# A change to a kernel

A Trainium2 kernel in raw Bass. Each change is traced through the code before it is run; then its result is given, and at the end why.

## The inputs

From the reference program:

~~~python
D_MODEL = 1024
BATCH = 1
SEQ = 256
DEPTH = 2
DN_HEADS = 8
DN_DK = 128
DN_DV = 128
DN_CONV = 4
DN_CHUNK = 64
SB_HEADS = 8
SB_DH = 64
SB_BLOCK = 128
D_FF = 3584
N_EXPERTS = 8
TOP_K = 2
MOE_BLOCK = 128
EPS = 1e-6
N_DENSE = (DEPTH + 1) // 2
N_MOE = DEPTH // 2
N_BRANCH = 2
DN_QK = DN_HEADS * DN_DK
DN_V = DN_HEADS * DN_DV
SB_W = SB_HEADS * SB_DH
_WIDTHS = (2 * DN_QK + DN_V, DN_V, DN_HEADS, DN_HEADS, SB_W, SB_W, SB_W, N_BRANCH * D_MODEL)
IN_COLS = sum(_WIDTHS)
SPLIT_AT = tuple(int(s) for s in np.cumsum(_WIDTHS)[:-1])
N_A_LAYERS = DEPTH // 2
N_B_LAYERS = DEPTH - N_A_LAYERS
D_FF_2 = 2816
RMS_EPS = 1e-6
S5_GROUP_CH = 16
S5_GROUPS = D_MODEL // S5_GROUP_CH
S5_STATE = 64
DT_MIN = 0.001
DT_MAX = 0.1
N_HEADS = 16
HEAD_DIM = D_MODEL // N_HEADS
N_KV_HEADS = 4
Q_PER_KV = N_HEADS // N_KV_HEADS
CMP_LEN = 32
CMP_STRIDE = 16
CMP_HIDDEN = 2 * HEAD_DIM
SEL_LEN = 64
SEL_TOPN = 8
WIN = 512
WIN_QB = 128
SEL_QB = 64
N_BRANCH_2 = 3
ATTN_SCALE = HEAD_DIM ** -0.5
def setup_inputs(seed=0):
    out = dict(first_inputs(seed))
    for name, value in second_inputs(seed + 1).items():
        if name != "x":
            out[name + "_2"] = value
    return out
def setup_inputs(seed=0):
    import zlib
    import numpy as np
    out = dict(_drawn_inputs(seed))
    spreads = {}
    factors = {'dn_out_norm': 4.417,
     'router_b': 4.964,
     'ffn1_norm_2': 4.886,
     'mix_norm_2': 6.028,
     'ffn2_norm_2': 5.365,
     's5_a_re_2': 64.0,
     's5_a_im_2': 2.705,
     's5_log_dt_2': 2.775,
     's5_b_re_2': 3.764,
     's5_b_im_2': 3.806,
     's5_c_re_2': 3.769,
     's5_c_im_2': 3.762,
     'kv_norm_2': 8.0,
     'k_norm_cmp_2': 36.566,
     'k_norm_slc_2': 8.0,
     'k_norm_win_2': 8.0,
     'cmp_pos_k_2': 8.0,
     'q_norm_2': 8.0,
     'cmp_pos_v_2': 8.0}
    for name, (base, spread) in spreads.items():
        noise = np.random.default_rng([zlib.crc32(name.encode()), seed]).standard_normal(out[name].shape)
        drawn = base * np.exp(spread * noise) if base else spread * noise
        out[name] = __import__('jax').numpy.asarray(drawn.astype(out[name].dtype))
    for name, factor in factors.items():
        out[name] = (out[name] * factor).astype(out[name].dtype)
    return out
~~~

## The kernel

This version passes the check below. Parts that the changes do not touch are left out, as marked.

~~~python
from contextlib import ExitStack
import concourse.bass as bass
from concourse import mybir
import numpy as np
F32 = mybir.dt.float32
U32 = mybir.dt.uint32
F32R = mybir.dt.float32r
ALU = mybir.AluOpType
ACT = mybir.ActivationFunctionType
AX = mybir.AxisListType.X
P = 128
TOK = 256
NT = TOK // P
D = 1024
KT = D // P
# ... lines 16 to 19 left out
EXPERTS = 8
BLK1 = FF1 // 256
# ... lines 22 to 24 left out
QH = 16
# ... lines 26 to 28 left out
RING = 6
UNIT = 2048
TWO_PI = 2 * np.pi
def columns(spec):
    at, out = 0, {}
    for name, width in spec:
        out[name] = at
        at += width
    out["width"] = at
    return out
CC = columns([("ident", 128), ("ones", 128), ("half_ones", 128), ("upper", 128), ("lower_strict", 128),
              ("key_after", 128), ("level0_lower", 128), ("level", 7 * 128), ("stick_mask", 384), ("iota", 8),
              ("cmp_add", NT * NCMP), ("cmp_mul", NT * NCMP), ("onehot", 511)])
PC = columns([("c", 8), ("ada_b", 96), ("norm_mix", 16), ("norm_ffn", 16), ("conv_w", 192), ("dn_out_norm", 2),
              ("dt_bias", 32), ("a_log", 32), ("final_norm", 8), ("router_b", 16), ("ffn1_norm", 16),
              ("mix_norm", 16), ("ffn2_norm", 16), ("s5_d", 8), ("kv_norm", 8), ("k_norm_cmp", 1),
# ... lines 45 to 55 stand in the diff
FINAL_NORM = 4
def program(nc, A):
    ctx = ExitStack()
    with ctx:
        def sb(name, cols, dt=F32):
            return ctx.enter_context(nc.sbuf_tensor(name, [P, cols], dt))
        sems = {}
        def sem(name):
            if name not in sems:
                sems[name] = ctx.enter_context(nc.semaphore(name))
            return sems[name]
        ATTENTION = dict(attn_vector=("kv_sq", "cmp_src", "kv_ms", "k_normed", "bias_tab", "kc_sq", "kc_ms", "q_sq", "q_ms", "cmp_arg", "cmp_p"),
                         attn_tensor=("kv_sum", "kv_vt", "bias_ps", "hid_ps", "cmp_ps", "kc_sum", "gate_logits", "q_sum", "cmp_logits", "cmp_pt"),
                         attn_scalar=("kv_rs", "hid", "kc_rs", "gate_exp", "q_rs", "cmp_exp"))
        def event(name):
            for group, names in ATTENTION.items():
                if name in names:
                    return sem(group), names.index(name) + 1
        def at(name, count, stage=0, total=None):
            return sem(name), stage * (TOTAL[name] if total is None else total) + count
        with ExitStack() as plain:
            ring = [plain.enter_context(nc.sbuf_tensor(f"ring{r}", [P, UNIT], F32)) for r in range(RING)]
        ring_low = [sb(f"ring_low{r}", UNIT, F32R) for r in range(RING)]
        X = sb("x", KT * TOK)
        CON = sb("constants", CC["width"])
        PAR = sb("parameters", PC["width"])
        WORK = 28160
        HB, FSB, FGB = WORK, WORK + 2048, WORK + 3072
        with nc.sbuf_tensor("before_gathered", [P, 8192], F32), nc.sbuf_tensor("gathered", [P, 8192], F32) as GATHERED:
            pass
        with nc.sbuf_tensor("big", [P, WORK], F32) as BIG, nc.sbuf_tensor("tail", [P, 4096], F32) as TAIL:
            pass
        PARTS = sb("parts", WORK, F32R)
        TAIL_PARTS = sb("tail_parts", 4096, F32R)
        H = TAIL[:, 0:KT * TOK]
        FS = TAIL[:, 2048:3072]
        FG = TAIL[:, 3072:4096]
        RS = sb("inverse_rms", TOK)
# ... lines 94 to 99 stand in the diff
        PS = ctx.enter_context(nc.psum_tensor("banks", [P, 8 * 512], F32))
        bank = [PS[:, b * 512:(b + 1) * 512] for b in range(8)]
        def view(t, off, dims, p0=0, pn=P):
            if t is BIG and off >= WORK:
                t, off = TAIL, off - WORK
            a = t if isinstance(t, bass.AP) else t[:, :]
            row = a.ap[0][0]
            return bass.AP(tensor=a.tensor, offset=a.offset + p0 * row + off, ap=[[row, pn]] + dims)
        def con(name, width=128, extra=0, p0=0, pn=P):
            return CON[p0:p0 + pn, CC[name] + extra:CC[name] + extra + width]
        def par(name, width, extra=0, p0=0, pn=P):
            return PAR[p0:p0 + pn, PC[name] + extra:PC[name] + extra + width]
        ident = con("ident")
        ones = con("ones")
        half_ones = con("half_ones")
        upper = con("upper")
        PROJ, CONV, SC = 0, 15360, 21504
        Z_, SBQ, SBK, SBV, GATES = 24 * TOK, 32 * TOK, 36 * TOK, 40 * TOK, 44 * TOK
        SLOT = dict(A=0, B=2048, C=4096, D=SC, E=SC + 2048, F=SC + 4096)
# ... lines 119 to 126 left out
        ACC = 0
# ... lines 128 to 136 left out
        def big(off, width, p0=0, pn=P):
            if off >= WORK:
                return TAIL[p0:p0 + pn, off - WORK:off - WORK + width]
            return BIG[p0:p0 + pn, off:off + width]
# ... lines 141 to 148 left out
        ROOM = ROOM_MIX = (SLOT["E"], SLOT["D"], SLOT["F"])
# ... lines 150 to 155 left out
        SPLITS, SPLIT_BLOCKS = {}, {}
        splits = blocks_before = 0
        for name, count in (("w_in0", 0), ("ffn", BLK1), ("w_in1", 0), ("ffn1_0", BLK2), ("ffn2_0", BLK2), ("ffn1_1", BLK2),
                            ("ffn2_1", BLK2)):
            SPLITS[name], SPLIT_BLOCKS[name] = splits, blocks_before
            splits += 3 * count if count else PROJECTIONS
            blocks_before += count
        INPUTS = {name: i for i, name in enumerate(SPLITS)}
# ... lines 164 to 167 left out
        MOE = UN["moe"]
        XHL = ((22528, 23552), (26624, WORK))
        XSLOT = (XW, XW + UNIT, XW + 2 * UNIT, SEL)
        def w1_at(b):
            return 3 * b - 1 if b else 0
        def w2_at(b):
            return 3 * b + 4 if b + 1 < BLK1 else 3 * BLK1 - 1
        def slot_at(q):
            return XSLOT[q % 4]
        def loop_rounds(blocks):
# ... lines 178 to 183 stand in the diff
            ins.then_inc(sem(name), 1)
            eng.wait_ge(sem(name), steps[name])
        stage_no = {}
        def stage_end(eng, who):
            stage_no[who] = stage_no.get(who, 0) + 1
            eng.drain().then_inc(sem("stage_done"), 1)
            eng.wait_ge(sem("stage_done"), 4 * stage_no[who])
        stage = ctx.enter_context(nc.Block())
        @stage.sync
        def _(sp):
            sp.dma_start(PAR[:, :], A["par"]).then_inc(sem("inputs"), 16)
            sp.dma_start(CON[:, :], A["con"]).then_inc(sem("inputs"), 16)
# ... lines 196 to 214 stand in the diff
                    q = 2 + 3 * (BLK1 * e + b)
                    here = MOE + 3 * BLK1 * e
                    if e + 1 < EXPERTS or b + 1 < BLK1:
                        nxt = here + w1_at(b + 1) if b + 1 < BLK1 else here + 3 * BLK1
                        pair_half(q, i, nxt, 0)
                        pair_half(q + 1, i, nxt, 1)
                    else:
# ... lines 222 to 228 stand in the diff
                expert_units(i, 0)
                expert_units(i, 1)
            expert_units(0, EXPERTS - 2)
            expert_units(0, EXPERTS - 1)
            rest = MOE + 3 * BLK1 * EXPERTS
# ... lines 234 to 248 stand in the diff
            sp.wait_ge(sem("stored"), 64)
        @stage.tensor
        def _(pe):
            def arrived(n, more=0):
                pe.wait_ge(sem(f"loaded{n % RING}"), more * 16 + 16 * (n // RING + 1))
            def tile(n, k):
                return ring[n % RING][:, k * P:(k + 1) * P]
            def cols_unit(n, dst, kt=KT, tiles=2, src=H, rounds=0, width=TOK, src_off=0, normed=None):
                arrived(n, rounds)
                for t in range(tiles):
                    for k in range(kt):
                        if normed is not None and t == 0:
                            pe.wait_ge(*at("normed", k + 1, normed))
                        mm = pe.matmul(dst(t), tile(n, k * tiles + t),
                                       src[:, src_off + k * width:src_off + (k + 1) * width],
                                       start=(k == 0), stop=(k == kt - 1))
                mm.then_inc(sem("unit_done"), 1)
            def half(b, t):
                return bank[b][:, t * TOK:(t + 1) * TOK]
            def norm(i, b):
                for t in range(KT):
                    if t % 2 == 0:
# ... lines 271 to 287 stand in the diff
                return pe.matmul(o, low, in_high, start=False, stop=stop, **kw)
            def cols_split(n, dst, room, first=None):
                for t in range(2):
                    for k in range(KT):
                        if first is not None and t == 0 and k % 2 == 0:
                            pe.wait_ge(*at("h_low", k // 2 + 1, INPUTS[first]))
                        c = (k * 2 + t) * P
                        mm = product(dst(t), parts(w_high(room, n) + c, P), ring_low[n % RING][:, c:c + P],
                                     parts(h_high(room) + k * TOK, TOK), parts(HB + k * TOK, TOK), k == 0, k == KT - 1)
                mm.then_inc(sem("unit_done"), 1)
            def project(l):
                for k in range(KT):
                    pe.wait_ge(*at("normed", k + 1, 2 * l))
                    for n in range(NT):
                        mm = pe.matmul(bank[6][:, n * 16:n * 16 + 16], H[:, k * TOK + n * P:k * TOK + (n + 1) * P],
                                       par("w_ba", 16, l * 128 + k * 16), start=(k == 0 and n == 0), stop=(k == KT - 1),
# ... lines 304 to 306 left out
                with pe.Fori(0, PROJECTIONS // RING) as i:
                    for u in range(RING):
                        pe.wait_ge(sem("evac"), l * 30 + i * RING + u + 1)
                        pe.wait_ge(sem("w_low"), i * RING + (SPLITS[f"w_in{l}"] + u + 1))
# ... lines 311 to 313 left out
            def delta(l):
# ... lines 315 to 325 left out
                pe.matmul(bank[4][:, 16:32], ones, SM[:, 64:80], start=True, stop=True).then_inc(sem("cum"), 1)
# ... lines 327 to 443 left out
            def down(n, par2, first=False, rounds=0):
# ... lines 445 to 450 left out
                mm.then_inc(sem("unit_done"), 1)
            def slots_up(i, q, k_half, block, xh, xl):
# ... lines 453 to 460 left out
                mm.then_inc(sem("unit_done"), 1)
            def slots_down(i, q, block, b, acc):
# ... lines 463 to 472 left out
                mm.then_inc(sem("unit_done"), 1)
# ... lines 474 to 504 left out
            def dense_up(i, q, block):
# ... lines 506 to 513 left out
                mm.then_inc(sem("unit_done"), 2)
# ... lines 515 to 533 left out
            def ffn_split(name, blocks, base, room):
                n, sp0, b0 = UN[name], SPLITS[name], SPLIT_BLOCKS[name]
                def step(p, i=0):
                    which, b = unit_role(p)
                    if p == 3 * blocks - 1:
                        which, b = 2, blocks - 1
                    elif which == 2 and p > 4:
                        b = b - 1
                    r = (n + p) % RING
                    pe.wait_ge(sem("w_low"), i * RING + (sp0 + p + 1))
                    if which < 2:
                        if b > 1:
                            pe.wait_ge(sem("gated"), i * 2 + (base + b - 1))
                        cols_split(n + p, lambda t: half(2 * (b % 2) + which, t), room, name if p == 0 else None)
                    else:
                        pe.wait_ge(sem("g_low"), i * 2 + (b0 + b + 1))
                        def out(o, f):
                            c = (f * KT + o) * P
                            g = (b % 2) * 512 + f * TOK
                            return product(half(4 + o // 2, o % 2), parts(w_high(room, n + p) + c, P),
# ... lines 554 to 559 stand in the diff
                                if o % 2 and o < KT - 1:
                                    mm.then_inc(sem("bank_out"), 1)
                        else:
                            for f in range(2):
                                for o in range(KT):
                                    mm = out(o, f)
                        mm.then_inc(sem("unit_done"), 1)
                for p in range(5):
                    step(p)
                with pe.Fori(0, loop_rounds(blocks)) as i:
                    for p in range(5, 11):
                        step(p, i)
# ... lines 572 to 582 stand in the diff
                combine(l)
                norm(2 * l + 1, 7)
                if l == 0:
                    ffn_split("ffn", BLK1, 0, ROOM)
# ... lines 587 to 593 left out
                for n in range(NT):
                    for k in range(KT):
                        mm = pe.matmul(bank[0][:, n * 8:n * 8 + 8], H[:, k * TOK + n * P:k * TOK + (n + 1) * P],
                                       par("router_w", 8, k * 8), start=(k == 0), stop=(k == KT - 1))
# ... lines 598 to 605 left out
                pe.matmul(bank[5][:, 128:256], ones, upper, start=True, stop=True).then_inc(sem("places"), 1)
# ... lines 607 to 793 left out
        def _(ve):
            def lk(ins):
                link(ve, "vector_step", ins)
            def tt(out, a, b, op):
                return ve.tensor_tensor(out, a, b, op)
            def norm_v(i, scale_off, shift, dst=None, split=None, room=ROOM):
                dst = H if dst is None else dst
                def h_low(c):
# ... lines 802 to 804 left out
                    tt(parts(HB + c * 512, 512), H[:, c * 512:(c + 1) * 512], parts(h_high(room) + c * 512, 512).bitcast(F32),
                       ALU.subtract).then_inc(sem("h_low"), 1)
                if split is not None:
                    w_low(UN[split], SPLITS[split] + 1, room)
                if i in SUMMED:
                    ve.wait_ge(*at("norm_rs", 1, SUMMED.index(i)))
                for t in range(KT):
                    w = NSC[:, t:t + 1] if scale_off is None else par(scale_off[0], 1, scale_off[1] + t)
                    ve.scalar_tensor_tensor(dst[:, t * TOK:(t + 1) * TOK], X[:, t * TOK:(t + 1) * TOK], w, RS[:, :],
# ... lines 814 to 816 left out
                if split is not None:
                    h_low(3)
                    w_low(UN[split] + 1, SPLITS[split] + 2, room)
            def w_low(n, count, room, i=0):
                ve.wait_ge(sem("w_high"), i * RING + count)
# ... lines 822 to 828 stand in the diff
                    g = (b % 2) * 512
                    if which == 1:
                        ve.wait_ge(sem("silu"), i * 2 + (base + b + 1))
                        ve.wait_ge(sem("unit_done"), i * RING + (n + p + 1))
                        tt(FG[:, g:g + 512], FS[:, g:g + 512], bank[2 * (b % 2) + 1][:, :], ALU.mult)\
                            .then_inc(sem("gated"), 1)
                    if p + 2 < 3 * blocks:
                        w_low(n + p + 2, sp0 + p + 3, room, i)
                    if which == 1:
# ... lines 838 to 843 stand in the diff
                    for p in range(5, 11):
                        step(p, i)
                for p in range(5 + 6 * loop_rounds(blocks), 3 * blocks - 1):
                    step(p)
            def slots_low(i, q):
                ve.wait_ge(sem("x_high"), i * 84 + (q + 1))
                r = (MOE + q) % RING
                tt(ring_low[r][:, :], ring[r][:, :], parts(slot_at(q), UNIT).bitcast(F32), ALU.subtract).then_inc(sem("x_low"), 1)
            def slots_in_low(i, e):
                ve.wait_ge(sem("xh_high"), i * 2 + (e + 1))
                xh, xl = XHL[e % 2]
                tt(parts(xl, 1024), GATHERED[:, bass.ds(i * 2048 + e * 1024, 1024)], parts(xh, 1024).bitcast(F32), ALU.subtract)\
                    .then_inc(sem("xh_low"), 1)
            def slots_gate(i, q, block):
                g = block % 2 * 512
                ve.wait_ge(sem("silu"), i * 28 + (BLK1 + block + 1))
                ve.wait_ge(sem("unit_done"), i * 84 + (MOE + q + 1))
                tt(FG[:, g:g + TOK], FS[:, g:g + TOK], bank[block % 2][:, TOK:2 * TOK], ALU.mult).then_inc(sem("gated"), 1)
            def slots_expert_v(i, e):
# ... lines 863 to 881 left out
                ve.wait_ge(sem("unit_done"), i * 84 + (MOE + last + 1))
# ... lines 883 to 896 left out
            def dense_gate(i, q, block):
                g = block % 2 * 512
                ve.wait_ge(sem("silu"), i * 28 + (BLK1 + block + 1))
                ve.wait_ge(sem("unit_done"), i * 84 + (MOE + q + 1))
                tt(FG[:, g:g + 512], FS[:, g:g + 512], bank[2 * (block % 2) + 1][:, :], ALU.mult).then_inc(sem("gated"), 1)
            def dense_expert_v(i, e):
# ... lines 903 to 907 left out
                ve.wait_ge(sem("unit_done"), i * 84 + (MOE + last + 1))
# ... lines 909 to 916 left out
            def experts_dense_v():
                ve.memset(GATHERED[:, :], 0.0)
                dense_gate(0, 1, 0)
                with ve.Fori(0, EXPERTS // 2 - 1) as i:
# ... lines 921 to 925 left out
            ve.wait_ge(sem("c_act"), 1)
            def weigh(u, done, rounds):
                ve.wait_ge(sem(f"loaded{u}"), rounds * 16 + 16 * (done // RING + 1))
                if not (isinstance(rounds, int) and done < 2):
                    ve.wait_ge(sem("unit_done"), rounds * RING + (done - 1))
                for k in range(KT):
# ... lines 932 to 948 stand in the diff
                    ve.wait_ge(*at("bank_out", b + 1, stage))
                else:
                    ve.wait_ge(sem("unit_done"), UN[name] + 3 * blocks)
            def mod(l, part, t=0, w=8):
                return MOD[:, l * 48 + part * 8 + t:l * 48 + part * 8 + t + w]
            for l in range(LAYERS):
                lk(ve.scalar_tensor_tensor(NSC[:, :], mod(l, 1), 1.0, par("norm_mix", 8, l * 8), ALU.add, ALU.mult))
                name = f"w_in{l}"
                norm_v(norms, None, True, split=name, room=ROOM_MIX)
# ... lines 958 to 963 stand in the diff
                    else:
                        ve.wait_ge(sem("conv_tap"), i * 4 + (l * 12 + j))
                    for t in range(KT):
                        x0 = i * 2048 + (PROJ + t * TOK)
                        y0 = i * 2048 + (CONV + t * TOK)
                        wj = PAR[:, bass.ds(i * 32 + (PC["conv_w"] + l * 96 + t * 4 + 3 - j), 1)]
                        if j == 0:
                            ins = ve.tensor_scalar(BIG[:, bass.ds(y0, TOK)], BIG[:, bass.ds(x0, TOK)], wj, None, ALU.mult)
                        else:
# ... lines 973 to 986 stand in the diff
                lk(ve.reciprocal(SM[:, 0:16], SM[:, 0:16]))
                lk(tt(view(SM, 16, [[8, 2], [1, 8]]), view(bank[6], 8, [[16, 2], [1, 8]]),
                      view(PAR, PC["dt_bias"] + l * 16, [[8, 2], [1, 8]]), ALU.add))
# ... lines 990 to 993 left out
                tt(view(BIG, SLOT["A"], [[P, 16], [1, P]]), view(CON, CC["upper"], [[0, 16], [1, P]]),
# ... lines 995 to 1051 left out
                lk(ve.tensor_copy(big(SLOT["A"], 512), bank[0][:, :]))
                lk(ve.tensor_copy(big(SLOT["A"] + 512, 512), bank[1][:, :]))
# ... lines 1054 to 1059 left out
                lk(ve.tensor_copy(big(SLOT["A"] + 1024, 512), bank[6][:, :]))
                lk(ve.tensor_copy(big(SLOT["A"] + 1536, 512), bank[7][:, :]))
# ... lines 1062 to 1089 left out
                n = UN[f"up{l}"]
                for b in range(4):
                    ve.wait_ge(sem("unit_done"), n + b + 1)
                    tt(big(SLOT["D"] + b * 512, 512), bank[b][:, :], big(GATES + b * 512, 512), ALU.mult)
                ve.wait_ge(sem("unit_done"), n + 6)
# ... lines 1095 to 1098 left out
                n = UN[f"w_out{l}"]
                for t in range(KT):
                    ve.wait_ge(sem("unit_done"), n + t // 2 + 1)
                    ins = ve.scalar_tensor_tensor(X[:, t * TOK:(t + 1) * TOK], bank[t // 2][:, (t % 2) * TOK:(t % 2 + 1) * TOK],
                                                  mod(l, 2, t, 1), X[:, t * TOK:(t + 1) * TOK], ALU.mult, ALU.add)
                    if t % 2:
                        ins.then_inc(sem("x_new"), 1)
                lk(ve.scalar_tensor_tensor(NSC[:, :], mod(l, 4), 1.0, par("norm_ffn", 8, l * 8), ALU.add, ALU.mult))
# ... lines 1107 to 1113 stand in the diff
                                                      mod(l, 5, t, 1), X[:, t * TOK:(t + 1) * TOK], ALU.mult, ALU.add)
                        if t % 2:
                            ins.then_inc(sem("x_new"), 1)
                    continue
                ve.wait_ge(sem("logits"), 1)
                lk(tt(SM[:, 0:16], bank[0][:, 0:16], par("router_b", 16), ALU.add))
# ... lines 1120 to 1179 left out
                for b in range(4):
# ... lines 1181 to 1185 left out
                    ins.then_inc(sem("x_new"), 1)
# ... lines 1187 to 1189 left out
            def ffn2(name, l, last=False):
                nonlocal norms, done_blocks
                which = name[:4] + "_norm"
                room = ROOM2.get(name, ROOM)
# ... lines 1194 to 1197 left out
                for b in range(4):
                    x_ready(b, name, BLK2, 1 + ("ffn1_0", "ffn2_0", "ffn1_1", "ffn2_1").index(name))
                    ve.scalar_tensor_tensor(X[:, b * 512:(b + 1) * 512], bank[4 + b][:, :], 0.5, X[:, b * 512:(b + 1) * 512],
                                            ALU.mult, ALU.add).then_inc(sem("result" if last else "x_new"), 1)
# ... lines 1202 to 1307 left out
            for b in range(4):
                ve.wait_ge(sem("glu_sig"), b + 1)
                lk(tt(big(SLOT["D"] + b * 512, 512), big(SLOT["D"] + b * 512, 512), big(YB + b * 512, 512), ALU.mult))
                tt(X[:, b * 512:(b + 1) * 512], X[:, b * 512:(b + 1) * 512], big(SLOT["D"] + b * 512, 512), ALU.add)\
                    .then_inc(sem("x_new"), 1)
# ... lines 1313 to 1315 left out
            for u in range(6):
                ve.wait_ge(sem("unit_done"), UN["kv"] + u + 1)
# ... lines 1318 to 1373 left out
            for u in range(4):
                ve.wait_ge(sem("unit_done"), UN["q"] + u + 1)
# ... lines 1376 to 1449 left out
            for b in range(4):
                ve.wait_ge(sem("unit_done"), UN["w_o"] + b + 1)
                tt(X[:, b * 512:(b + 1) * 512], X[:, b * 512:(b + 1) * 512], bank[b][:, :], ALU.add).then_inc(sem("x_new"), 1)
            ffn2("ffn2_1", 1, last=True)
        @stage.scalar
        def _(se):
            act = se.activation
            def lk(ins):
                link(se, "scalar_step", ins)
            def w_hi(n, room, i=0):
                se.wait_ge(sem(f"loaded{n % RING}"), i * 16 + 16 * (n // RING + 1))
                se.wait_ge(sem("unit_done"), i * RING + (n - 1))
                act(parts(w_high(room, n), UNIT), ring[n % RING][:, :], ACT.Copy).then_inc(sem("w_high"), 1)
            def ffn_split_s(name, blocks, base, room):
                n, b0 = UN[name], SPLIT_BLOCKS[name]
                def step(p, i=0):
                    which, b = unit_role(p)
                    g = (b % 2) * 512
                    if p + 2 < 3 * blocks:
                        w_hi(n + p + 2, room, i)
                    if which == 0:
                        se.wait_ge(sem("unit_done"), i * RING + (n + p + 1))
                        if b > 1:
                            se.wait_ge(sem("g_low"), i * 2 + (b0 + b - 1))
                        act(FS[:, g:g + 512], bank[2 * (b % 2)][:, :], ACT.Silu).then_inc(sem("silu"), 1)
                    if which == 1:
                        se.wait_ge(sem("gated"), i * 2 + (base + b + 1))
                        act(parts(FSB + g, 512), FG[:, g:g + 512], ACT.Copy).then_inc(sem("g_high"), 1)
# ... lines 1478 to 1484 left out
            def norm_s(i, shift=None, split=None, room=ROOM):
# ... lines 1486 to 1489 left out
                if i in SUMMED:
                    se.preload_act_table_set("natural_log_exp_and_others")
                    for c in range(4):
                        if i in UPDATED:
                            se.wait_ge(*at("x_new", c + 1, UPDATED.index(i)))
# ... lines 1495 to 1499 left out
                if i in SUMMED:
                    se.wait_ge(*at("norm_sum", 1, SUMMED.index(i)))
                    lk(act(LNB[:, :], bank[NORM_BANK[i]][:, 0:TOK], ACT.Ln, bias=EPSB[:, 0:1], scale=1 / D))
                    act(RS[:, :], LNB[:, :], ACT.Exp, scale=-0.5).then_inc(sem("norm_rs"), 1)
                for t in range(KT):
                    if shift is not None:
                        l, part = shift
                        se.wait_ge(sem("norm_scaled"), counts["scaled"] + t + 1)
                        act(H[:, t * TOK:(t + 1) * TOK], H[:, t * TOK:(t + 1) * TOK], ACT.Identity,
                            bias=MOD[:, l * 48 + part * 8 + t:l * 48 + part * 8 + t + 1]).then_inc(sem("normed"), 1)
                    if split is not None and t % 2:
                        c = t // 2
                        se.wait_ge(*at("normed", t + 1, i))
                        act(parts(h_high(room) + c * 512, 512), H[:, c * 512:(c + 1) * 512], ACT.Copy).then_inc(sem("h_high"), 1)
# ... lines 1514 to 1516 left out
            def slots_high(i, q):
                r = (MOE + q) % RING
                se.wait_ge(sem(f"loaded{r}"), i * (14 * 16) + 16 * ((MOE + q) // RING + 1))
                if q >= 4:
                    se.wait_ge(sem("unit_done"), i * 84 + (MOE + q - 3))
                act(parts(slot_at(q), UNIT), ring[r][:, :], ACT.Copy).then_inc(sem("x_high"), 1)
# ... lines 1523 to 1525 left out
            def expert_silu(i, q, block, width):
                g = block % 2 * 512
                se.wait_ge(sem("unit_done"), i * 84 + (MOE + q + 1))
                se.wait_ge(sem("gated"), i * 28 + (BLK1 + block - 1))
                src = bank[block % 2][:, 0:TOK] if width == TOK else bank[2 * (block % 2)][:, :]
                act(FS[:, g:g + width], src, ACT.Silu).then_inc(sem("silu"), 1)
            def slots_expert_s(i, e):
                units = 3 * BLK1 * EXPERTS
                for b in range(BLK1):
# ... lines 1535 to 1541 left out
                    act(turned(FSB, b), bank[6 + b % 2][:, 0:TOK], ACT.Copy).then_inc(sem("x_turned_high"), 1)
# ... lines 1543 to 1546 left out
                    if q + 5 < units:
                        slots_high(i, q + 5)
            def experts_slots_s():
# ... lines 1550 to 1554 left out
                with se.Fori(0, EXPERTS // 2 - 1) as i:
# ... lines 1556 to 1559 left out
            def experts_dense_s():
                expert_silu(0, 1, 0, 512)
                with se.Fori(0, EXPERTS // 2 - 1) as i:
                    for block in range(2 * BLK1):
                        expert_silu(i, 3 + 3 * block, block + 1, 512)
                for block in range((EXPERTS - 2) * BLK1, EXPERTS * BLK1 - 1):
# ... lines 1566 to 1572 stand in the diff
                name = f"w_in{l}"
                norm_s(norms, (l, 0), split=name, room=ROOM_MIX)
                norms += 1
                def evacuate(p, dst):
                    i, u = (0, p) if isinstance(p, int) else p
                    if isinstance(p, tuple) or p + 2 < PROJECTIONS:
                        w_hi(UN[name] + u + 2, ROOM_MIX, i)
                    se.wait_ge(sem("unit_done"), i * RING + (UN[name] + u + 1))
                    act(dst, bank[u % RING][:, :], ACT.Copy).then_inc(sem("evac"), 1)
                def silus(i):
                    se.wait_ge(sem("conv_tap"), i * 4 + (l * 12 + 4))
                    c = BIG[:, bass.ds(i * 2048 + CONV, 2048)]
                    act(c, c, ACT.Silu)
                with se.Fori(0, 2) as i:
                    for u in range(RING):
                        evacuate((i, u), BIG[:, bass.ds(i * 3072 + (PROJ + u * 512), 512)])
                with se.Fori(0, 2) as i:
# ... lines 1590 to 1599 left out
                act(view(SM, 0, [[8, 2], [1, 8]]), view(bank[6], 0, [[16, 2], [1, 8]]), ACT.Exp, scale=-1.0).then_inc(sem("beta_exp"), 1)
# ... lines 1601 to 1682 left out
            def ffn2(name):
                nonlocal norms, done_blocks
                room = ROOM2.get(name, ROOM)
# ... lines 1686 to 1689 left out
            act(SM[:, 0:32], par("log_dt", 32), ACT.Exp).then_inc(sem("s5_dt"), 1)
# ... lines 1691 to 1701 left out
            for u in range(4):
                se.wait_ge(sem("unit_done"), UN["glu"] + u + 1)
# ... lines 1704 to 1761 left out
        @stage.gpsimd
        def _(po):
            def lk(ins):
# ... lines 1765 to 1770 stand in the diff
                stage_end(po, "po")
                for s in range(6):
# ... lines 1773 to 1775 left out
                        po.tensor_tensor(view(BIG, LTS[s % 2] + q * 512, [[P, 4], [1, P]]), view(BIG, SLOT["C"] + q * 512, [[P, 4], [1, P]]),
                                         view(CON, CC["level"] + (s + 1) * P, [[0, 4], [1, P]]), ALU.mult).then_inc(sem("level_mask"), 1)
                stage_end(po, "po")
# ... lines 1779 to 1784 stand in the diff
            po.wait_ge(*at("x_new", 4, UPDATED.index(FINAL_NORM)))
            for i, name in enumerate(("b_re", "b_im", "c_re", "c_im")):
                po.dma_start(big(S5P + i * 512, 512), A[name]).then_inc(sem("s5_here"), 16)
# ... lines 1788 to 1824 left out
            for i, name in enumerate(("w1_k", "w1_v")):
                po.dma_start(big(W1 + i * 4096, 4096), A[name]).then_inc(sem("w1_here"), 16)
# ... lines 1827 to 1834 left out
def laid_out(inputs):
# ... lines 1836 to 1848 left out
    wall = np.empty((NUNITS, P, UNIT), np.float32)
    at = 0
# ... lines 1851 to 1893 left out
    par = np.zeros((P, PC["width"]), np.float32)
# ... lines 1895 to 1923 left out
    def first(w):
# ... lines 1925 to 1960 left out
def build(nc):
    A = {}
    for name, shape in (("wall", (NUNITS, P, UNIT)), ("par", (P, PC["width"])), ("con", (P, CC["width"])), ("x", (P, 2048)),
                        ("b_re", (P, 512)), ("b_im", (P, 512)), ("c_re", (P, 512)), ("c_im", (P, 512)),
                        ("w1_k", (P, 4096)), ("w1_v", (P, 4096))):
        A[name] = nc.dram_tensor(f"in_{name}", shape, F32, kind="ExternalInput").ap()
    A["tab"] = nc.dram_tensor("bias_table", (QH, 384), F32, kind="Internal").ap()
    A["out"] = nc.dram_tensor("out", (P, 2048), F32, kind="ExternalOutput").ap()
# ... lines 1969 to 1978 left out
~~~

## The check

Each version is built for the chip and then run in the instruction-level simulator with its race detector on. The run must end, and the outputs must be finite and agree with the reference within bounds. A version can fail by a data race, a semaphore race, a deadlock, NaN or inf, wrong values, a read of memory that it has not written, or a refusal by the build. The simulator fills memory that was never written with NaN and refuses most reads of bytes that still belong to an earlier tile.

## Change 1, to the kernel above

~~~diff
--- before.py
+++ after.py
@@ -45,11 +45,13 @@
               ("k_norm_slc", 1), ("k_norm_win", 1), ("q_norm", 1), ("a_re", 32), ("a_im", 32), ("log_dt", 32),
               ("pos_k", 32), ("pos_v", 32), ("w_ba", 256), ("router_w", 64), ("w_gate", 384), ("w2_k", 128),
               ("w2_v", 128), ("rel_bias", 16)])
-UN = columns([("ada0", 24), ("ada1", 24), ("w_in0", 30), ("up0", 6), ("w_out0", 4), ("ffn", 3 * BLK1),
+LATER = 40
+FIRST = 8
+UN = columns([("ada0", FIRST), ("w_in0", 30), ("up0", 6), ("w_out0", 4), ("ffn", 3 * BLK1),
               ("w_in1", 30), ("up1", 6), ("w_out1", 4), ("moe", 3 * BLK1 * EXPERTS),
               ("ffn1_0", 3 * BLK2), ("glu", 4), ("ffn2_0", 3 * BLK2), ("kv", 6), ("ffn1_1", 3 * BLK2),
               ("q", 4), ("w_o", 4), ("ffn2_1", 3 * BLK2)])
-NUNITS = UN["width"]
+NUNITS = UN["width"] + LATER
 TOTAL = dict(norm_sq=4, norm_sum=1, norm_rs=1, normed=8, x_new=4, ba=4, h_low=4, h_high=4, bank_out=3)
 SUMMED = (0, 1, 2, 3, 4, 5, 6, 7, 8, 10, 11)
 UPDATED = (1, 2, 3, 4, 6, 7, 8, 10, 11)
@@ -94,6 +96,7 @@
         LNB = sb("log_mean_square", TOK)
         EPSB = sb("epsilon", 2)
         MOD = sb("modulation", 96)
+        ADA_C = sb("silu_c", 8)
         NSC = sb("norm_scale", 8)
         SM = sb("small", 1280)
         SMU = sb("small_idx", 32, U32)
@@ -178,6 +181,23 @@
             return (blocks - 3) // 2
         tab_dram = A["tab"]
         HID = (6 * 512, 7 * 512 + 384)
+        MIX_UNITS = 12
+        WEIGH_OPS = 9
+        ADA_SLOTS = ((PROJ + 11264, PROJ + 13312), (0, 2048, 4096, 6144))
+        ADA_FFN = 8192
+        def ada_slot(n):
+            if n < MIX_UNITS:
+                s = 1 if n >= 10 else n % 2
+                return s, big(ADA_SLOTS[0][s], UNIT), (n // 2 + 1 if s == 0 else n // 2 + 1 if n < 10 else n - 4)
+            m = n - MIX_UNITS
+            s = m % 4
+            return s, big(ADA_SLOTS[1][s], UNIT), (5, 7, 0, 0)[s] + m // 4 + 1
+        def ada_sum(n):
+            if n >= MIX_UNITS:
+                return big(ADA_FFN + (n - MIX_UNITS) * TOK, TOK)
+            if n >= 6:
+                return big(FSB + 512 + (n - 6) * TOK, TOK)
+            return (big(27648, TOK), big(27904, TOK), RS[:, :], LNB[:, :], SM[:, 960:960 + TOK], big(FSB, TOK))[n]
         steps = {}
         def link(eng, name, ins):
             steps[name] = steps.get(name, 0) + 1
@@ -196,19 +216,22 @@
             sp.dma_start(X[:, :], A["x"]).then_inc(sem("inputs"), 16)
             for r in range(RING):
                 sp.dma_start(ring[r][:, :], A["wall"][r]).then_inc(sem(f"loaded{r}"), 16)
+            for n in range(RING, 2 * RING):
+                sp.wait_ge(sem("unit_done"), n - RING + 1)
+                sp.dma_start(ring[n % RING][:, :], A["wall"][n if n < FIRST else n + LATER]).then_inc(sem(f"loaded{n % RING}"), 16)
             whole = MOE // RING
-            with sp.Fori(1, whole) as m:
+            with sp.Fori(2, whole) as m:
                 for r in range(RING):
                     sp.wait_ge(sem("unit_done"), m * RING + (r + 1 - RING))
-                    sp.dma_start(ring[r][:, :], A["wall"][m * RING + r]).then_inc(sem(f"loaded{r}"), 16)
+                    sp.dma_start(ring[r][:, :], A["wall"][m * RING + (r + LATER)]).then_inc(sem(f"loaded{r}"), 16)
             for n in range(whole * RING, MOE):
                 sp.wait_ge(sem("unit_done"), n - RING + 1)
-                sp.dma_start(ring[n % RING][:, :], A["wall"][n]).then_inc(sem(f"loaded{n % RING}"), 16)
+                sp.dma_start(ring[n % RING][:, :], A["wall"][n + LATER]).then_inc(sem(f"loaded{n % RING}"), 16)
             def pair_half(q, i, unit, k_half):
                 r = (MOE + q) % RING
                 sp.wait_ge(sem("unit_done"), i * 84 + (MOE + q - RING + 1))
                 sp.dma_start(view(ring[r], 0, [[1024, 2], [1, 1024]]),
-                             A["wall"][bass.ds(i * 84 + unit, 2), :, k_half * 1024:(k_half + 1) * 1024]
+                             A["wall"][bass.ds(i * 84 + (unit + LATER), 2), :, k_half * 1024:(k_half + 1) * 1024]
                              .rearrange("u p c -> p u c")).then_inc(sem(f"loaded{r}"), 16)
             def expert_units(i, e):
                 for b in range(BLK1):
@@ -222,7 +245,7 @@
                         q -= 2
                     r = (MOE + q + 2) % RING
                     sp.wait_ge(sem("unit_done"), i * 84 + (MOE + q + 2 - RING + 1))
-                    sp.dma_start(ring[r][:, :], A["wall"][i * 84 + (here + w2_at(b))]).then_inc(sem(f"loaded{r}"), 16)
+                    sp.dma_start(ring[r][:, :], A["wall"][i * 84 + (here + w2_at(b) + LATER)]).then_inc(sem(f"loaded{r}"), 16)
             pair_half(0, 0, MOE, 0)
             pair_half(1, 0, MOE, 1)
             with sp.Fori(0, EXPERTS // 2 - 1) as i:
@@ -234,15 +257,16 @@
             first = -(-rest // RING)
             for n in range(rest, first * RING):
                 sp.wait_ge(sem("unit_done"), n - RING + 1)
-                sp.dma_start(ring[n % RING][:, :], A["wall"][n]).then_inc(sem(f"loaded{n % RING}"), 16)
-            whole = NUNITS // RING
+                sp.dma_start(ring[n % RING][:, :], A["wall"][n + LATER]).then_inc(sem(f"loaded{n % RING}"), 16)
+            units = UN["width"]
+            whole = units // RING
             with sp.Fori(first, whole) as m:
                 for r in range(RING):
                     sp.wait_ge(sem("unit_done"), m * RING + (r + 1 - RING))
-                    sp.dma_start(ring[r][:, :], A["wall"][m * RING + r]).then_inc(sem(f"loaded{r}"), 16)
-            for n in range(whole * RING, NUNITS):
+                    sp.dma_start(ring[r][:, :], A["wall"][m * RING + (r + LATER)]).then_inc(sem(f"loaded{r}"), 16)
+            for n in range(whole * RING, units):
                 sp.wait_ge(sem("unit_done"), n - RING + 1)
-                sp.dma_start(ring[n % RING][:, :], A["wall"][n]).then_inc(sem(f"loaded{n % RING}"), 16)
+                sp.dma_start(ring[n % RING][:, :], A["wall"][n + LATER]).then_inc(sem(f"loaded{n % RING}"), 16)
             for b in range(4):
                 sp.wait_ge(sem("result"), b + 1)
                 sp.dma_start(A["out"][:, b * 512:(b + 1) * 512], X[:, b * 512:(b + 1) * 512]).then_inc(sem("stored"), 16)
@@ -271,17 +295,22 @@
                         pe.wait_ge(*at("norm_sq", t // 2 + 1, SUMMED.index(i)))
                     mm = pe.matmul(half(b, 0), ones, big(SQ0 + t * TOK, TOK), start=(t == 0), stop=(t == KT - 1))
                 mm.then_inc(sem("norm_sum"), 1)
-            def ada(l):
-                with pe.Fori(0, 4) as i:
-                    for u in range(RING):
-                        n = UN[f"ada{l}"] + u
-                        pe.wait_ge(sem("weighted"), i * (RING * KT) + (n + 1) * KT)
-                        for t in range(2):
-                            for chain in range(2):
-                                mm = pe.matmul(PS[:, bass.ds(i * 12 + (l * 48 + 2 * u + t), 1)],
-                                               big(ACC + (2 * (u % 2) + chain) * TOK + t * P, P), ones[:, 0:1],
-                                               start=(chain == 0), stop=(chain == 1))
-                        mm.then_inc(sem("unit_done"), 1)
+            def ada():
+                for n in range(FIRST):
+                    pe.wait_ge(sem("weighted"), (n + 1) * KT)
+                    for t in range(2):
+                        for chain in range(2):
+                            mm = pe.matmul(bank[0][:, 2 * n + t:2 * n + t + 1],
+                                           big(ACC + (2 * (n % 2) + chain) * TOK + t * P, P), ones[:, 0:1],
+                                           start=(chain == 0), stop=(chain == 1))
+                    mm.then_inc(sem("unit_done"), 1)
+            def ada_later(first, count, o, col):
+                pe.wait_ge(sem("ada_weighed"), (first + count) * WEIGH_OPS)
+                for n in range(count):
+                    for t in range(2):
+                        c = col + 2 * n + t
+                        mm = pe.matmul(o[:, c:c + 1], ada_sum(first + n)[:, t * P:(t + 1) * P], ones[:, 0:1], start=True, stop=True)
+                mm.then_inc(sem("ada_summed"), 1)
             def product(o, high, low, in_high, in_low, start, stop, **kw):
                 pe.matmul(o, high, in_high, start=start, stop=False, **kw)
                 pe.matmul(o, high, in_low, start=False, stop=False, **kw)
@@ -554,6 +583,8 @@
                                            ring_low[r][:, c:c + P], parts(FSB + g, TOK), parts(FGB + g, TOK),
                                            p == 4 and f == 0 and o % 2 == 0, True, skip_group_check=True)
                         if p == 3 * blocks - 1:
+                            if name == "ffn":
+                                ada_later(MIX_UNITS, 12, bank[1], 0)
                             for o in range(KT):
                                 out(o, 0)
                                 mm = out(o, 1)
@@ -572,11 +603,14 @@
                 for p in range(5 + 6 * loop_rounds(blocks), 3 * blocks):
                     step(p)
             pe.wait_ge(sem("inputs"), 48)
-            ada(0)
-            ada(1)
+            ada()
             for l in range(LAYERS):
                 norm(2 * l, 0 if l else 7)
+                if l:
+                    ada_later(24, 16, bank[7], 0)
                 project(l)
+                if l == 0:
+                    ada_later(0, MIX_UNITS, bank[6], 64)
                 stage_end(pe, "pe")
                 delta(l)
                 stick(l)
@@ -822,7 +856,7 @@
                 r = n % RING
                 tt(ring_low[r][:, :], ring[r][:, :], parts(w_high(room, n), UNIT).bitcast(F32), ALU.subtract)\
                     .then_inc(sem("w_low"), 1)
-            def ffn_split_v(name, blocks, base, room):
+            def ffn_split_v(name, blocks, base, room, beside=None):
                 n, sp0, b0 = UN[name], SPLITS[name], SPLIT_BLOCKS[name]
                 def step(p, i=0):
                     which, b = unit_role(p)
@@ -838,6 +872,11 @@
                         ve.wait_ge(sem("g_high"), i * 2 + (b0 + b + 1))
                         tt(parts(FGB + g, 512), FG[:, g:g + 512], parts(FSB + g, 512).bitcast(F32), ALU.subtract)\
                             .then_inc(sem("g_low"), 1)
+                if name == "ffn":
+                    for p in range(3 * blocks - 1):
+                        step(p)
+                        beside(p)
+                    return
                 for p in range(5):
                     step(p)
                 with ve.Fori(0, loop_rounds(blocks)) as i:
@@ -932,17 +971,38 @@
                     acc = big(ACC + (2 * (u % 2) + k % 2) * TOK, TOK)
                     w = ring[u][:, k * TOK:(k + 1) * TOK]
                     if k < 2:
-                        ve.tensor_scalar(acc, w, SM[:, k:k + 1], None, ALU.mult).then_inc(sem("weighted"), 1)
+                        ve.tensor_scalar(acc, w, ADA_C[:, k:k + 1], None, ALU.mult).then_inc(sem("weighted"), 1)
                     else:
                         ve.wait_ge(sem("weighted"), rounds * (RING * KT) + (done * KT + k - 1))
-                        ve.scalar_tensor_tensor(acc, w, SM[:, k:k + 1], acc, ALU.mult, ALU.add).then_inc(sem("weighted"), 1)
-            for u in range(RING):
-                weigh(u, u, 0)
-            with ve.Fori(0, 7) as i:
-                for u in range(RING):
-                    weigh(u, RING + u, i)
-            ve.wait_ge(sem("unit_done"), UN["ada1"] + 24)
-            lk(ve.tensor_tensor(MOD[:, :], PS[:, 0:96], par("ada_b", 96), ALU.add))
+                        ve.scalar_tensor_tensor(acc, w, ADA_C[:, k:k + 1], acc, ALU.mult, ALU.add).then_inc(sem("weighted"), 1)
+            for u in range(FIRST):
+                weigh(u % RING, u, 0)
+            ve.wait_ge(sem("unit_done"), FIRST)
+            lk(ve.tensor_tensor(MOD[:, 0:2 * FIRST], bank[0][:, 0:2 * FIRST], par("ada_b", 2 * FIRST), ALU.add))
+            def weigh_later(n):
+                s, w, loads = ada_slot(n)
+                ve.wait_ge(sem(f"ada_loaded{s}"), 16 * loads)
+                done = n * WEIGH_OPS
+                acc = (ada_sum(n), big(FSB + TOK, TOK) if n < MIX_UNITS else big(ADA_FFN + 28 * TOK, TOK))
+                for k in range(KT):
+                    if k < 2:
+                        if n and k:
+                            ve.wait_ge(sem("ada_weighed"), done)
+                        ve.tensor_scalar(acc[k % 2], w[:, k * TOK:(k + 1) * TOK], ADA_C[:, k:k + 1], None, ALU.mult)\
+                            .then_inc(sem("ada_weighed"), 1)
+                    else:
+                        ve.wait_ge(sem("ada_weighed"), done + k - 1)
+                        ve.scalar_tensor_tensor(acc[k % 2], w[:, k * TOK:(k + 1) * TOK], ADA_C[:, k:k + 1], acc[k % 2],
+                                                ALU.mult, ALU.add).then_inc(sem("ada_weighed"), 1)
+                ve.wait_ge(sem("ada_weighed"), done + KT)
+                tt(acc[0], acc[0], acc[1], ALU.add).then_inc(sem("ada_weighed"), 1)
+            def mod_later(times, o, first, width):
+                ve.wait_ge(sem("ada_summed"), times)
+                lk(tt(MOD[:, first:first + width], o, par("ada_b", width, first), ALU.add))
+            FFN_WEIGHS = dict(zip([1, 2, 3, 4, 5, 6] + [p for p in range(7, 39) if (p - 5) % 3 != 1], range(MIX_UNITS, LATER)))
+            def weigh_beside(p):
+                if p in FFN_WEIGHS:
+                    weigh_later(FFN_WEIGHS[p])
             norms = 0
             def x_ready(b, name, blocks, stage):
                 if b < 3:
@@ -958,6 +1018,8 @@
                 norms += 1
                 for p in range(2, 8):
                     w_low(UN[name] + p, SPLITS[name] + p + 1, ROOM_MIX)
+                    if l == 0:
+                        weigh_later(p - 2)
                 def tap(i, j):
                     if j == 0:
                         ve.wait_ge(sem("evac"), i * 4 + (l * 30 + 6 + 4))
@@ -973,14 +1035,28 @@
                             ins = ve.scalar_tensor_tensor(BIG[:, bass.ds(y0 + j, TOK - j)], BIG[:, bass.ds(x0, TOK - j)], wj,
                                                           BIG[:, bass.ds(y0 + j, TOK - j)], ALU.mult, ALU.add)
                     ins.then_inc(sem("conv_tap"), 1)
-                with ve.Fori(0, 3) as i:
-                    for u in range(RING):
-                        w_low(UN[name] + 8 + u, SPLITS[name] + 9 + u, ROOM_MIX, i)
-                        if u % 3 < 2:
-                            tap(i, u // 3 * 2 + u % 3)
+                if l == 0:
+                    for i in range(3):
+                        for u in range(RING):
+                            p = 8 + i * RING + u
+                            w_low(UN[name] + p, SPLITS[name] + p + 1, ROOM_MIX)
+                            if u % 3 < 2:
+                                tap(i, u // 3 * 2 + u % 3)
+                            else:
+                                weigh_later(6 + 2 * i + u // 3)
+                else:
+                    with ve.Fori(0, 3) as i:
+                        for u in range(RING):
+                            w_low(UN[name] + 8 + u, SPLITS[name] + 9 + u, ROOM_MIX, i)
+                            if u % 3 < 2:
+                                tap(i, u // 3 * 2 + u % 3)
                 for p in range(26, PROJECTIONS):
                     w_low(UN[name] + p, SPLITS[name] + p + 1, ROOM_MIX)
                 stage_end(ve, "ve")
+                if l == 0:
+                    mod_later(1, bank[6][:, 64:88], 16, 24)
+                else:
+                    mod_later(3, bank[7][:, 0:32], 64, 32)
                 tt(big(SLOT["D"], 4096), big(CONV, 4096), big(CONV, 4096), ALU.mult).then_inc(sem("qk_sq"), 1)
                 ve.wait_ge(*at("beta_exp", 1, l, 1))
                 lk(ve.tensor_scalar(SM[:, 0:16], SM[:, 0:16], 1.0, None, ALU.add))
@@ -1107,7 +1183,8 @@
                 norm_v(norms, None, True, split="ffn" if l == 0 else None)
                 norms += 1
                 if l == 0:
-                    ffn_split_v("ffn", BLK1, 0, ROOM)
+                    ffn_split_v("ffn", BLK1, 0, ROOM, weigh_beside)
+                    mod_later(2, bank[1][:, 0:24], 40, 24)
                     for t in range(KT):
                         x_ready(t // 2, "ffn", BLK1, 0)
                         ins = ve.scalar_tensor_tensor(X[:, t * TOK:(t + 1) * TOK], bank[4 + t // 2][:, (t % 2) * TOK:(t % 2 + 1) * TOK],
@@ -1566,7 +1643,7 @@
                     expert_silu(0, 3 + 3 * block, block + 1, 512)
             se.wait_ge(sem("eps_set"), 1)
             se.wait_ge(sem("inputs"), 48)
-            act(SM[:, 0:8], par("c", 8), ACT.Silu).then_inc(sem("c_act"), 1)
+            act(ADA_C[:, :], par("c", 8), ACT.Silu).then_inc(sem("c_act"), 1)
             se.nop().then_inc(sem("evac"), 6)
             norms = 0
             for l in range(LAYERS):
@@ -1765,6 +1842,15 @@
                 link(po, "pool_step", ins)
             po.memset(EPSB[:, 0:1], EPS)
             po.memset(EPSB[:, 1:2], float(-0.5 * np.log(P))).then_inc(sem("eps_set"), 1)
+            def ada_load(n):
+                s, w, _ = ada_slot(n)
+                po.dma_start(w, A["wall"][FIRST + n]).then_inc(sem(f"ada_loaded{s}"), 16)
+            for n in range(MIX_UNITS):
+                if n < 2:
+                    po.wait_ge(sem("unit_done"), FIRST)
+                else:
+                    po.wait_ge(sem("ada_weighed"), (n if n > 9 else n - 1) * WEIGH_OPS)
+                ada_load(n)
             for l in range(LAYERS):
                 stage_end(po, "po")
                 stage_end(po, "po")
@@ -1779,6 +1865,13 @@
                 stage_end(po, "po")
                 stage_end(po, "po")
                 stage_end(po, "po")
+                if l == 0:
+                    for n in range(MIX_UNITS, LATER):
+                        if n < MIX_UNITS + 4:
+                            po.wait_ge(*at("x_new", 4, UPDATED.index(1)))
+                        else:
+                            po.wait_ge(sem("ada_weighed"), (n - 3) * WEIGH_OPS)
+                        ada_load(n)
             stage_end(po, "po")
             stage_end(po, "po")
             stage_end(po, "po")
~~~

### Trace

1. Hunks, in order.
   - `UN`: `ada0`/`ada1` (48 units) become `ada0` of `FIRST` = 8. `NUNITS` adds `LATER` = 40.
   - `ADA_C`: a new SBUF buffer of 8 columns.
   - `ada_slot`, `ada_sum`: landing and sum places in BIG, TAIL, `RS`, `LNB`, `SM`.
   - Sync: wall indices move by 40, units 6 to 11 are unrolled, Fori starts at 2.
   - Tensor: `ada()` in bank 0; `ada_later` in banks 6, 1, 7 with `ada_weighed`, `ada_summed`.
   - Vector: "ffn" unrolled with `beside`; `weigh_later`, `mod_later`, the layer 0 tap loop unrolled.
   - Scalar: silu of c goes to `ADA_C`.
   - Pool: `ada_load` on `ada_loaded0..3`, at the start and after layer 0's stages.

2. Numbering. `i * 84` for two experts gives BLK1 = 14; D_FF_2 = 2816 gives BLK2 = 11. The new width is 8+30+6+4+42+30+6+4+336+33+4+33+6+33+4+4+33 = 616, and NUNITS = 656, the old width. Old w_in0 began at wall unit 48; unit 8 now loads `A["wall"][n + LATER]` = 48. Wall units 8 to 47 are `FIRST + n` for n = 0..39. The row order is unchanged.

3. Ring loads. The slots first get 0..5, then 6..11. MOE = 130, whole = 21, so the Fori covers 12..125 and the tail 126..129. Unit 12 waits `unit_done` >= 7, which is unit 6 done in slot 0. The experts end at 466; first = 78, so 466 and 467 load, then 468..611, then 612..615. Each slot receives load n//6+1, the count that `arrived` and `w_hi` use. The shift of 40 is even, so any two-way alternation by n keeps its phase; Fori steps of 6 and 84 keep ring slots fixed.

4. First eight units. `weigh(u % RING, u, 0)`: u = 7 waits `loaded1` >= 32 and `unit_done` >= 6, so its accumulator pair, last used by unit 5, is free. PE waits `weighted` >= 64 for the last. Vector then reads `bank[0][:, 0:16]` after `unit_done` >= 8. Does project overwrite bank 0 early? Its unit 0 waits `w_low`, issued after that linked add. Closed. `ADA_C` is written before `c_act`, on which Vector waits.

5. Space. In bytes per partition: ring_low 49152, x 8192, parts 112640, tail 16384, parameters about 6488, constants about 11020 (with 15 compressed keys), RS and LNB 2048, eps 8, MOD 384, NSC 32, SM 5120, SMU 128: about 211596. `ADA_C` adds 32, against about 212,800. It fits.

6. Mix loads. Slot 0 is 11264..13311, slot 1 is 13312..15359. Slot 0 gets n = 0,2,4,6,8 (counts 1..5); slot 1 gets 1,3,5,7,9,10,11 (counts 1..7). Load 2 waits 9 ops, load 9 waits 72 (n = 7 finished), load 10 waits 90 and load 11 waits 99. Each reuse follows its last read, with one DMA per semaphore in flight.

7. Do evacuations hit the slots? Unit 22 writes 11264. PE's unit 22 needs `w_low` p = 22, issued after `weigh_later(9)` (after p = 19), hence after n = 8 left slot 0. Unit 26 writes 13312 and needs p = 26, after `weigh_later(11)` at p = 25. Closed. Taps read the projections only at 0..6143.

8. Sum places, layer 0. 27648..28159 lies beyond F (25600..27647) and before TAIL. n = 5, acc1 and n = 6..11 fill TAIL 2048..4095, the FS/FG space. `RS` and `LNB`: the `norm_rs` wait orders Scalar's use of both, and the `h_low`/`normed` chain puts Vector's own RS reads before n = 2. `SM` 960..1215 is in bounds. PE reads all twelve before its `stage_end`.

9. `weigh_later` inside. Nine increments: k = 2 waits done+1, the end waits done+8, and k = 1 with n > 0 waits done so the old acc1 was consumed. Correct for n = 0, 20, 39.

10. Summing, layer 0. PE waits 108, then writes bank 6 columns 64..87 with `start=True`. Are the ba sums in columns 0..31 lost? The Trainium skill's PSUM page says `first_mm` clears bits, not data, and the ba groups had stopped. Values survive.

11. Reading bank 6. `mod_later(1, bank[6][:, 64:88], 16, 24)` runs after `stage_end` with `ada_summed` already met. Scalar reads bank 6 for `beta_exp`, also after that stage. The old Vector read waited `beta_exp`; this one does not. The PSUM page counts reads against reads on one bank and quadrant as a collision. The columns are disjoint, so no bytes conflict. Lines 1590 to 1599, which set what precedes Scalar's read, are left out; a table load or wait there could separate the two. This stays open as a possible bank conflict.

12. FFN loads. n = 12..15 wait `x_new` >= 4; n = 16 waits 13*9, which is n = 12 consumed. Counts continue from 5 and 7. Slots 0..8191, sums 8192..15359, acc1 15360..15615; the ffn rooms are at 21504 and above. The address of `SQ0`, which norm 1 squares into, is left out, so its clearance cannot be confirmed.

13. `FFN_WEIGHS`: 6 keys, plus 7..38 (32) less 9,12,..,36 (10), total 28 = n 12..39. The unrolled steps 0..40 use absolute p with i = 0, the same counts as the 5 rounds of six that they replace. Pool reaches its last wait, 36*9, during the ffn, so the next barrier is reachable.

14. `ada_later(12, 12, bank[1], 0)` at p = 41 waits 216; Vector's remaining work needs no later unit, so no cycle. Bank 1 last held block 12; the final step, p = 41, waits for block 13's `g_low`, after that read. `mod_later(2)` precedes norm 2 on Vector, and PE's bank 1 unit in project follows it through `normed`.

15. Layer 1: bank 7 was last read by the residual add before `x_new`, which norm 2's squares wait for. PE reads 11264..15359 before project, hence before evacuation 22. Vector's read follows the barrier; the first lines of `delta` are left out, so PE's earliest bank 7 write cannot be placed.

16. Columns: 16 + 24 + 24 + 32 = 96. Layer 0's parts 2 to 4 arrive before `mod(l, 2)`, part 5 and layer 1's parts 0 and 1 after the ffn and before use, the rest after layer 1's project. Scalar's shifts follow `norm_scaled`.

17. Forecast: every printed count, slot and order closes. The riskiest new access is the slot 0 landing, closed by unit 22's `w_low` wait. The remaining danger is the unordered bank 6 read, possible rather than certain. A pass is more likely.

Verdict before the run: it passes the check (chance of passing: 66 in 100).

### Result

The version failed with a data race.

~~~text
PsumBankConflict: PSUM bank conflict (core 0): DVE READ(banks) and the earlier Activation READ(banks) both use PSUM bank 6, partitions 0-31, and nothing orders them: the earlier instruction is Activation instruction #85 and engine DVE is only synchronized with Activation instructions through #84.
Prior Instruction I-20401 : ACT Activation wait:S[stage_done]>=4 out=[dt.float32@small_set:[[1280, 128], [1, 16]]] in=[dt.float32@banks_set+3072:[[4096, 128], [16, 2], [1, 8]], 0, -1, 0] func=ActivationFunctionType.Exp  update:S[beta_exp]++1
Current Instruction I-15530 : DVE TensorTensor wait:S[ada_summed]>=1 out=[dt.float32@modulation_set+16:[[96, 128], [1, 24]]] in=[dt.float32@banks_set+3136:[[4096, 128], [1, 24]], dt.float32@parameters_set+24:[[1622, 128], [1, 24]]] op=AluOpType.add  update:S[vector_step]++1
~~~

## Trying a fix

Step 11 left this open: Activation #85 is the `beta_exp` read of `bank[6]`, which waits `stage_done` >= 4, and the DVE read is `mod_later(1, bank[6][:, 64:88], 16, 24)`, which waits only `ada_summed`. The repair makes Vector wait for `beta_exp` first, still ahead of `qk_sq`.

~~~diff
--- before.py
+++ after.py
@@ -1055,4 +1055,5 @@
                 stage_end(ve, "ve")
                 if l == 0:
+                    ve.wait_ge(*at("beta_exp", 1, l, 1))
                     mod_later(1, bank[6][:, 64:88], 16, 24)
                 else:
~~~

The wait orders the Scalar read of bank 6 before Vector's. The message shows that read waiting only for the stage barrier, so no cycle through `qk_sq` is likely. No count or space changes, and the later `beta_exp` wait stays true. The printed users of banks 1 and 7 show no such pair. The unseen place of `SQ0` and the unseen start of `delta` could still hide a second fault in the ffn or layer 1, but a pass is more likely. Chance of passing: 72 in 100.

The patched version passed the check.

The run confirms that one added wait on `beta_exp` clears the reported pair, and that in the check no second fault lay behind it; the patched version was not run on a chip. The patch cures the fault and keeps all of the change. It gives up the overlap of Scalar's Exp with layer 0's `qk_sq` product, which now comes after the wait. The guess about `qk_sq` held: the run ended. The place ahead of `qk_sq` was a choice, not a need: `mod_later` put below the `beta_exp` wait that already stood there would be ordered after the Exp too.

## Why change 1 failed

The rule comes from the message and the Trainium skill's PSUM page alike: two engines may not use one bank and quadrant at once, reads included, whatever the columns.

Before the change, the first printed Vector read of bank 6 in this stretch, the `dt_bias` add, came after the wait for `beta_exp`.

A chip would be harmed if the reads overlapped: the PSUM page reports `PSUM_COLLISION`, status 1004 and wrong data for ScalarE against VectorE reads. This kernel on a chip: not run.

The trace in hindsight. Step 11 found the exact pair and the rule that reads collide, then left it open because lines 1590 to 1599 might separate the two. Step 17 ranked it "possible rather than certain" and forecast a pass. What was assumed is that time between the reads could excuse them. The detector needs an order, and a table load on Scalar before the Exp gives none. A Scalar wait would give one only if it waited on Vector's read or on something ordered after that read. On Vector's side the wait has to be on the Exp or on something ordered after it, and the printed lines show that none stood there.

Step 17's "every printed count, slot and order closes" was therefore false for this pair. Its "The remaining danger" also passed over steps 12 and 15, which left the `SQ0` clearance and layer 1's bank 7 use open. The patched version passes the check with the `SQ0` layout and layer 1's bank 7 use unchanged.

To carry over. When a new read is placed right after a barrier, list every other engine's accesses to the same PSUM bank and quadrant after the same barrier. Require an order between the two, by a wait or a chain of waits, even if both only read, in disjoint columns.
